# A change to a kernel

A Trainium2 kernel in raw Bass. Each change is traced through the code before it is run; then its result is given, and at the end why.

## The inputs

From the reference program:

~~~python
D_MODEL = 1024
BATCH = 1
SEQ = 512
DEPTH = 1
N_HEADS = 8
N_KV_GROUPS = 2
GROUP_SIZE = N_HEADS // N_KV_GROUPS
HEAD_DIM = 64
NSA_WIDTH = N_HEADS * HEAD_DIM
KV_WIDTH = N_KV_GROUPS * HEAD_DIM
CMP_STRIDE = 16
CMP_BLOCK = 2 * CMP_STRIDE
CMP_HIDDEN = 256
SEL_BLOCK = 64
SEL_PER_CMP = SEL_BLOCK // CMP_STRIDE
N_SELECT = 16
WINDOW = 512
Q_BLOCK = 128
LRU_WIDTH = 512
LRU_BLOCKS = 8
LRU_BLOCK_DIM = LRU_WIDTH // LRU_BLOCKS
CONV_WIDTH = 4
LRU_C = 8.0
N_BUCKETS = 32
MAX_DISTANCE = 128
N_BRANCHES = 2
EPS = 1e-6
NEG = -1e30
FORCE_SCORE = 1e9
IN_SIZES = (NSA_WIDTH, 6 * KV_WIDTH, NSA_WIDTH, 3 * N_HEADS, LRU_WIDTH, LRU_WIDTH, N_BRANCHES * D_MODEL)
D_IN = NSA_WIDTH + 6 * KV_WIDTH + NSA_WIDTH + 3 * N_HEADS + LRU_WIDTH + LRU_WIDTH + N_BRANCHES * D_MODEL
M_HEADS = 4
M_HEAD_DIM = 128
M_WIDTH = M_HEADS * M_HEAD_DIM
CHUNK = 64
D_HEADS = 4
D_HEAD_DIM = 64
D_V_DIM = 2 * D_HEAD_DIM
D_WIDTH = D_HEADS * D_V_DIM
ROPE_THETA = 500000.0
ROPE_DIM = D_HEAD_DIM // 4
def setup_inputs(seed=0):
    out = dict(first_inputs(seed))
    for name, value in second_inputs(seed + 1).items():
        if name != "x":
            out[name + "_2"] = value
    return out
def setup_inputs(seed=0):
    import zlib
    import numpy as np
    out = dict(_drawn_inputs(seed))
    spreads = {}
    factors = {'q_norm_gain': 7.312,
     'k_norm_gain': 5.484,
     'cmp_b1': 7.085,
     'lru_ba': 8.0,
     'lru_bx': 8.0,
     'norm1_w_2': 6.824,
     'b_igate_2': 64.0,
     'conv_b_2': 57.942,
     'mlstm_norm_w_2': 5.03,
     'q_norm_w_2': 8.0,
     'k_norm_w_2': 8.0,
     'lam_q1_2': 64.0,
     'lam_k1_2': 64.0,
     'lam_q2_2': 8.0,
     'lam_k2_2': 8.0,
     'subln_w_2': 4.897,
     'norm2_w_2': 2.866,
     'b_rg_2': 6.79,
     'b_re_2': 5.318}
    for name, (base, spread) in spreads.items():
        noise = np.random.default_rng([zlib.crc32(name.encode()), seed]).standard_normal(out[name].shape)
        drawn = base * np.exp(spread * noise) if base else spread * noise
        out[name] = __import__('jax').numpy.asarray(drawn.astype(out[name].dtype))
    for name, factor in factors.items():
        out[name] = (out[name] * factor).astype(out[name].dtype)
    return out
~~~

## The kernel

This version passes the check below. Parts that the changes do not touch are left out, as marked.

~~~python
import numpy as np
import concourse.bass as bass
from concourse import mybir
F32 = mybir.dt.float32
I32 = mybir.dt.int32
U32 = mybir.dt.uint32
ALU = mybir.AluOpType
ACT = mybir.ActivationFunctionType
AX = mybir.AxisListType
S, D = 512, 1024
NT = 4
NEG = -1e30
# ... lines 13 to 64 left out
    def __init__(self, sem, step=1):
        self.sem, self.step, self.n, self.values = sem, step, 0, {}
    def up(self, *name):
        self.n += self.step
        self.values[name] = self.n
        return self.sem, self.step
    def at(self, *name):
        return self.sem, self.values.get(name, 0)
# ... lines 73 to 75 left out
        self.free, self.filled = (free, n), (full, 1)
        self.full, self.read, self.out = (full, n + 1), (free, 1), (free, n + 1)
# ... lines 78 to 84 left out
    def take(self, lo, hi, *name):
        i = self.turn.get((lo, hi), lo)
        self.turn[lo, hi] = lo + (i + 1 - lo) % (hi - lo)
        u = self.uses[name] = Use(self.aps[i], self.fulls[i], self.frees[i], self.n[i])
        self.n[i] += 1
        return u
    def use(self, *name):
        return self.uses.get(name) or Use(self.aps[0], self.fulls[0], self.frees[0], 0)
# ... lines 93 to 95 left out
    def wait_ge(self, sem, value):
        if self.seen.get(str(sem), 0) < value:
            self.e.wait_ge(sem, value)
            self.seen[str(sem)] = value
# ... lines 100 to 102 left out
    def take(self, *a, **k):
        return self
# ... lines 105 to 114 left out
def build(nc, A, out, CD, COFF, CSMALL):
    counts = []
    def sig(*names, step=1):
        made = [Count(nc.alloc_semaphore(n), step) for n in names]
        counts.extend(made)
        return made if len(made) > 1 else made[0]
# ... lines 121 to 123 left out
    X = sbuf("X", NT * D)
    HT = sbuf("HT", 8 * S)
# ... lines 126 to 132 left out
    B = Banks([nc.alloc_psum_tensor(f"PS{i}", [128, 512], F32).ap() for i in range(8)],
              [nc.alloc_semaphore(f"bank{i}_full") for i in range(8)],
              [nc.alloc_semaphore(f"bank{i}_free") for i in range(8)])
# ... lines 136 to 144 left out
    xs = X.rearrange("p (i d) -> p i d", i=NT)
    hT = HT.rearrange("p (c t) -> p c t", c=8)
    ident, ones = k("ident"), k("ones")
    eps, one = k("eps"), k("one")
    def tile(i):
        return slice(i * 128, (i + 1) * 128)
    def wv(slot, kc, nw):
        return W[slot][:, 0:kc * nw].rearrange("p (c n) -> p c n", c=kc)
    def wsrc(w, n0, nw):
        return w.rearrange("(c p) n -> p c n", p=128)[:, :, n0:n0 + nw]
# ... lines 155 to 168 left out
    HS, HR = small(48), small(48)
# ... lines 170 to 173 left out
    KCT = small(31)
# ... lines 175 to 181 left out
    CSM, SC = small(8), small(248)
    NMASK = SC[:, 0:128]
    scv = SC.rearrange("p (h c) -> p h c", h=8)
# ... lines 185 to 212 left out
    QT = area(2048).rearrange("p (c t) -> p c t", c=4)
# ... lines 214 to 218 left out
    BC = area(4 * 248).rearrange("p (i h c) -> p i h c", i=4, h=8)
# ... lines 220 to 237 left out
    YT = QT
# ... lines 239 to 244 left out
    w1in, w2in = A["w_in"], A["w_in_2"][0]
# ... lines 246 to 284 left out
    half_t = [hT[:, 4 * a:4 * a + 4, 256 * b:256 * b + 256] for a in range(2) for b in range(2)]
# ... lines 286 to 336 left out
    x_in = sig(*[f"x{i}_in" for i in range(NT)], step=16)
# ... lines 338 to 343 left out
    ring = sig(*[f"ring{i}_in" for i in range(4)], step=16)
# ... lines 345 to 348 left out
    part_in = sig("ada_half0_in", "ada_half1_in", step=16)
    b1_in = sig("b1_in", step=16)
# ... lines 351 to 356 stand in the diff
    lru_act, lru_dve, gate_act = sig("lru_act", "lru_dve", "gate_act")
    sel_act, sel_dve = sig("sel_act", "sel_dve")
# ... lines 359 to 370 left out
    dmax_dve, dexp_act, diff_dve, hd_act = sig("dmax_dve", "dexp_act", "diff_dve", "hd_act")
    om_act, om_dve = sig("om_act", "om_dve")
# ... lines 373 to 379 stand in the diff
    def act_loads(act, wa):
        act.dma_start(K[:, 0:129], CD[:, 0:129]).then_inc(*consts_in.up())
# ... lines 382 to 421 left out
    def pe_norm(pe, wp):
        u = B.take(0, 8, "gain")
# ... lines 424 to 435 stand in the diff
            wp.wait_ge(*u.free)
            wp.wait_ge(*norm_dve.at("xn", i))
# ... lines 438 to 440 left out
    def act_norm(act, wa):
        def turned(i):
            u = B.use("xT", i, 1)
            wa.wait_ge(*B.use("gain").out)
            wa.wait_ge(*u.full)
# ... lines 446 to 451 stand in the diff
            wa.wait_ge(*norm_act.at("sum", i))
            wa.wait_ge(*consts_in.at())
            act.activation(RS[:, i:i + 1], SS[:, i:i + 1], ACT.Sqrt, bias=eps, scale=1.0 / D).then_inc(*norm_act.up("root", i))
            if i:
# ... lines 456 to 461 stand in the diff
        dve.tensor_copy(NGC, u.ap[:, 0:8]).then_inc(*u.read)
        def turned(i):
            u = B.use("xT", i, 0)
            wd.wait_ge(*B.use("gain").out)
            wd.wait_ge(*u.full)
            dve.tensor_tensor(hT[:, 0:4, tile(i)], u.ap.rearrange("p (c t) -> p c t", c=4), fv(NGC[:, 0:1], [[1, 4], [0, 128]]),
                              ALU.mult).then_inc(*u.read)
        for i in range(NT):
            wd.wait_ge(*norm_act.at("root", i))
            dve.reciprocal(RS[:, i:i + 1], RS[:, i:i + 1]).then_inc(*norm_dve.up("rs", i))
            wd.wait_ge(*norm_dve.at("rs", i))
            dve.tensor_scalar(xn1[:, i, :], xs[:, i, :], RS[:, i:i + 1], None, ALU.mult).then_inc(*norm_dve.up("xn", i))
# ... lines 474 to 482 stand in the diff
    def pe_line(pe, wp, lines):
        for j in lines:
            u = B.take(0, 8, "line", j)
            wp.wait_ge(*u.free)
            wp.wait_ge(*line_in.at())
            wp.wait_ge(*ones_set.at())
            pe.matmul(u.ap[0:8, :], REL[0:33, :], LM[0:33, j * 512:(j + 1) * 512], start=True, stop=True).then_inc(*u.filled)
    def dve_line(dve, wd, lines):
        for j in lines:
            u = B.use("line", j)
            wd.wait_ge(*u.full)
            dve.tensor_copy(LINE[0:8, j * 512:(j + 1) * 512], u.ap[0:8, :]).then_inc(*u.read)
# ... lines 495 to 504 left out
    def pe_bias(pe, wp):
# ... lines 506 to 511 left out
        for i in range(NT):
            u = B.take(0, 8, "bc", i)
# ... lines 514 to 517 left out
    def pe_cols(pe, wp):
        u = B.take(0, 8, "cols")
        wp.wait_ge(*u.free)
        wp.wait_ge(*rows_in.at())
        pe.transpose(u.ap[:, 0:nA], ROWA[0:nA, :], ident[0:nA, 0:nA])
        pe.transpose(u.ap[:, 128:128 + nB], ROWB[0:nB, :], ident[0:nB, 0:nB]).then_inc(*u.filled)
    def act_bias(act, wa):
# ... lines 525 to 529 left out
        for i in range(NT):
            u = B.use("bc", i)
            wa.wait_ge(*u.full)
            act.activation(BC[:, i].rearrange("p h c -> p (h c)"), u.ap[:, 0:248], ACT.Copy).then_inc(*u.read)
    def dve_cols(dve, wd):
        wd.wait_ge(*more_in.at())
        u = B.use("cols")
        wd.wait_ge(*u.full)
# ... lines 538 to 544 stand in the diff
        sp.dma_start(wv(2, 8, 512), wsrc(w1in, 1816, 512)).then_inc(*ring[2].up("u"))
    def pe_tokens(pe, wp, name, slot, nw, tiles=range(NT)):
        for i in tiles:
            u = B.take(0, 8, name, i)
            wp.wait_ge(*u.free)
            wp.wait_ge(*ring[slot].at(name))
            wait_hT(wp, i)
# ... lines 552 to 563 stand in the diff
            u = B.use("q", i)
            wa.wait_ge(*u.full)
            wa.wait_ge(*B.use("bc", 3).full)
            act.activation(QR[:, i, :].rearrange("p (r g d) -> p g r d", r=4, g=2),
                           u.ap.rearrange("p (g r d) -> p g r d", g=2, r=4), ACT.Copy).then_inc(*u.read)
    def act_kw(act, wa, tiles):
        for i in tiles:
            u = B.use("kw", i)
            wa.wait_ge(*u.full)
            act.activation(KV[:, i, 256:512], u.ap[:, 0:256], ACT.Copy)
            act.activation(SG[:, i, :], u.ap[:, 256:280], ACT.Copy).then_inc(*u.read)
    def act_headnorm(act, wa):
# ... lines 576 to 578 left out
        wa.wait_ge(*B.use("kw", 3).out)
# ... lines 580 to 584 left out
        act.activation(HR, HS, ACT.Sqrt, bias=eps, scale=1.0 / 64).then_inc(*hn_act.up("root"))
    def dve_headnorm(dve, wd):
        wd.wait_ge(*hn_act.at("q"))
        dve.tensor_reduce(HS[:, 0:32], SQ.rearrange("p (n d) -> p n d", d=64), AX.X, ALU.add)
        for j in range(2):
            wd.wait_ge(*hn_act.at("k", j))
            dve.tensor_reduce(HS[:, 32 + 8 * j:40 + 8 * j], GBC[:, 512 * j:512 * j + 512].rearrange("p (n d) -> p n d", d=64),
                              AX.X, ALU.add).then_inc(*hn_dve.up("sum", j))
        wd.wait_ge(*hn_act.at("root"))
# ... lines 594 to 609 left out
    def pe_u(pe, wp, ms):
        for m in ms:
# ... lines 612 to 614 left out
            for c in range(8):
                t = pe.matmul(u.ap, wv(2, 8, 512)[:, c, tile(m)], hT[:, c, :], start=c == 0, stop=c == 7)
# ... lines 617 to 624 left out
    def dve_clear(dve, wd):
        wd.wait_ge(*B.use("xT", 3, 1).out)
# ... lines 627 to 642 left out
    def pe_blocks(pe, wp):
        for kk in range(2):
            for g in range(2):
                u = B.take(0, 8, "st", kk, g)
                wp.wait_ge(*u.free)
                wp.wait_ge(*B.use("kv", 3).out)
# ... lines 649 to 666 left out
    def dve_st(dve, wd):
        wd.wait_ge(*B.use("cols").out)
        for kk in range(2):
            dve.memset(ST[kk][:, :, 62:64], 0.0).then_inc(*hn_dve.up("pad", kk))
            for g in range(2):
                u = B.use("st", kk, g)
                wd.wait_ge(*u.full)
                for h in range(2):
                    pr = slice(64 * h, 64 * h + 64)
                    t = dve.tensor_tensor(ST[kk][pr, :, g * 31:(g + 1) * 31], fv(u.ap[pr, h:h + 1], [[2, 16], [16, 31]]),
                                          fv(ca["pe"][pr, 16 * kk:16 * kk + 1], [[1, 16], [0, 31]]), ALU.add)
                t.then_inc(*u.read)
    def act_turns(act, wa):
        wa.wait_ge(*hn_dve.at("qg"))
        wa.wait_ge(*ada_dve.at(EARLY - 1, 7))
        for r in range(4):
            u = B.use("qT", r)
            wa.wait_ge(*u.full)
            act.activation(QT[:, r, :], u.ap, ACT.Identity, scale=QG).then_inc(*u.read)
# ... lines 686 to 698 left out
    def sp_cmp(sp, ws):
        for kk in range(2):
            if kk:
                sp_early(sp, ws, range(0, 5))
            ws.wait_ge(*B.use(("kv", "q")[kk], 3).full)
# ... lines 704 to 752 left out
    def act_cmp(act, wa):
# ... lines 754 to 756 left out
        act.activation(CR[0:31, :], CS[0:31, :], ACT.Sqrt, bias=eps[0:31], scale=1.0 / 64).then_inc(*cmp_act.up("root"))
    def dve_cmp(dve, wd):
# ... lines 759 to 764 left out
        wd.wait_ge(*cmp_act.at("root"))
# ... lines 766 to 781 left out
    def act_gates(act, wa):
        u = B.use("kcT")
        wa.wait_ge(*u.full)
        act.activation(KCT, u.ap[:, 0:31], ACT.Identity, scale=ca["kg"][:, 0:1]).then_inc(*u.read)
# ... lines 786 to 792 left out
        wa.wait_ge(*B.use("kw", 3).out)
# ... lines 794 to 799 left out
    def act_scalars(act, wa):
        wa.wait_ge(*B.use("cols").out)
        act.activation(L1, ca["lam"], ACT.Exp, scale=-1.0).then_inc(*spl_act.up("exp"))
        wa.wait_ge(*spl_dve.at("one"))
        act.activation(L3, L2, ACT.Ln).then_inc(*spl_act.up("ln"))
        wa.wait_ge(*rope_dve.at("angle"))
        act.activation(SIN, RD, ACT.Sin).then_inc(*rope_act.up("sin"))
        act.activation(SH, RD, ACT.Sin, scale=0.5).then_inc(*rope_act.up("half"))
        wa.wait_ge(*rope_dve.at("dots"))
        act.activation(LV[0:1, 0:2], LV[0:1, 0:2], ACT.Exp).then_inc(*rope_act.up("lam"))
    def dve_scalars(dve, wd):
# ... lines 811 to 847 left out
        turn("lv", dve.tensor_tensor(LV[0:1, 2:3], LV[0:1, 1:2], LV[0:1, 0:1], ALU.subtract))
# ... lines 849 to 854 left out
    ATT_PARTS = 16
# ... lines 856 to 858 left out
    def sp_attention(sp, ws):
        sp_early(sp, ws, range(5, EARLY))
        ws.wait_ge(*B.use("kw", 3).full)
        for r in range(4):
            for g in range(2):
                n = 128 * r + 64 * g
                sp.dma_start(wv(3, 8, 512)[:, :, n:n + 64],
                             wsrc(w1in, 1280 + 256 * g + 64 * r, 64)).then_inc(*ring[3].up("gn"))
        ws.wait_ge(*B.use("hid").full)
        sp.dma_start(wv(1, 8, 512), wsrc(w1in, 2328, 512)).then_inc(*ring[1].up("gl"))
        ws.wait_ge(*B.use("u", 3).full)
        sp.dma_start(wv(2, 8, 512), wsrc(w1in, 2840, 512)).then_inc(*ring[2].up("ga", 0))
        ws.wait_ge(*B.use("gn", 3).full)
        sp.dma_start(wv(3, 8, 512), wsrc(w1in, 3352, 512)).then_inc(*ring[3].up("ga", 1))
    def pe_gate(pe, wp, name, slot, m, quarter):
# ... lines 874 to 877 left out
        w = wv(slot, 8, 512)
        for c in (2 * quarter, 2 * quarter + 1):
            t = pe.matmul(u.ap, w[:, c, tile(m)], hT[:, c, :], start=c == 0, stop=c == 7)
        if quarter == 3:
            t.then_inc(*u.filled)
    def pe_compressed(pe, wp, i, x):
# ... lines 884 to 898 stand in the diff
            wp.wait_ge(*sel_dve.at("p", i))
            for h4 in range(4):
                t = pe.transpose(u.ap[0:31, tile(h4)], scv[:, 4 * (ph - 3) + h4, :], ident)
            t.then_inc(*u.filled)
    def pe_values(pe, wp, p):
# ... lines 904 to 909 left out
        if p % 8 == 4:
            wp.wait_ge(*B.use("ct", i, 1).out)
            wp.wait_ge(*B.use("cmp", 1).out)
            for g in range(2):
                gr = slice(64 * g, 64 * g + 64)
                pe.matmul(u.ap[gr, :], VC[0:31, gr], PCT[g][0:31, :], start=False, stop=False)
        for j in range(i + 1):
            for g in range(2):
                gr = slice(64 * g, 64 * g + 64)
# ... lines 919 to 922 left out
    def pe_ada(pe, wp, p):
        kind, quarter = divmod(PARTS[p], 4)
        a = ada_sum(p)
        u = B.take(0, 8, "ada", p) if p < EARLY else B.take(6, 7, "ada", p) if p < ATT_PARTS else B.take(6, 8, "ada", p)
        wp.wait_ge(*u.free)
        wp.wait_ge(*ada_dve.at(p, 7))
        if kind in (2, 5):
            wp.wait_ge(*bars_dve.at(p))
            pe.matmul(u.ap[:, 0:256], ones, a, start=True, stop=True).then_inc(*u.filled)
        else:
            for j in range(2):
                t = pe.matmul(u.ap[:, j:j + 1], a[:, tile(j)], ones[:, 0:1], start=True, stop=True)
            t.then_inc(*u.filled)
    PARTS = [nb for kind in (0, 1, 3, 4, 2, 5) for nb in range(4 * kind, 4 * kind + 4)]
    def pe_attention(pe, wp):
        for step in range(STEPS):
            p, r = ada_at(step)
            if r == 2 and EARLY < p <= ATT_PARTS:
                pe_ada(pe, wp, p - 1)
# ... lines 942 to 949 left out
            if step < NU and step % 2 == 0:
# ... lines 951 to 956 left out
                for g in range(2):
                    gr = slice(64 * g, 64 * g + 64)
                    pe.matmul(u[g].ap[:, 0:n], QT[gr, r, tile(i)], KT[gr, br, 0:n], start=True, stop=True).then_inc(*u[g].filled)
# ... lines 960 to 980 left out
    def act_lru(act, wa, step):
# ... lines 982 to 989 left out
        if step == 12:
            wa.wait_ge(*lru_dve.at("t", 3))
            act.activation(glf, glf, ACT.Sqrt, scale=2.0).then_inc(*lru_act.up("root"))
# ... lines 993 to 995 left out
    def dve_lru(dve, wd, step):
# ... lines 997 to 1009 left out
        if 13 <= step < 17:
# ... lines 1011 to 1014 left out
            wd.wait_ge(*lru_act.at("root"))
# ... lines 1016 to 1043 left out
            act.activation((IG1, RG)[half][:, x // 4, :], u.ap, ACT.Copy).then_inc(*u.read)
    def dve_compressed(dve, wd, i, x):
# ... lines 1046 to 1059 stand in the diff
            wd.wait_ge(*sel_dve.at("max", i))
            dve.tensor_tensor(scv, scv, fv(CSM, [[1, 8], [0, 31]]), ALU.subtract).then_inc(*sel_dve.up("sub", i))
        if ph == 2:
            wd.wait_ge(*sel_act.at("exp", i))
            dve.tensor_reduce(CSM, scv, AX.X, ALU.add).then_inc(*sel_dve.up("sum", i))
# ... lines 1065 to 1069 left out
            dve.tensor_tensor(scv, scv, fv(k("maskc")[:, i * 31:i * 31 + 1], [[0, 8], [1, 31]]), ALU.mult).then_inc(*sel_dve.up("mask", i))
            wd.wait_ge(*sel_dve.at("mask", i))
            dve.tensor_tensor(scv, scv, fv(CSM, [[1, 8], [0, 31]]), ALU.mult).then_inc(*sel_dve.up("p", i))
    def act_compressed(act, wa, i, x):
        ph = x - 4
        if i == NT:
            return
        if ph == 1:
            wa.wait_ge(*sel_dve.at("sub", i))
            act.activation(SC, SC, ACT.Exp, scale=-1.0).then_inc(*sel_act.up("exp", i))
        if 2 < ph < 5:
            u = B.use("ct", i, ph - 3)
            wa.wait_ge(*u.full)
            wa.wait_ge(*(av_pe.at(8 * i - 4) if i else B.use("hid").full))
            act.activation(PCT[ph - 3][0:31, :], u.ap[0:31, :], ACT.Copy).then_inc(*u.read)
    def act_attention(act, wa):
        for step in range(STEPS):
# ... lines 1087 to 1110 left out
    def pool_attention(pool, wg):
        wada = A["w_ada_2"][0].rearrange("(c p) n -> p c n", p=128)
        for step in range(NU + 2):
            p, half = divmod(step - 34, 4)
            p += EARLY
            if EARLY <= p < ATT_PARTS and half in (0, 2):
# ... lines 1117 to 1125 left out
    EADA = [glf.rearrange("p (c n) -> p c n", c=8), QT.rearrange("p c t -> p (c t)").rearrange("p (c n) -> p c n", c=8)]
    EACC = KT.rearrange("p b t -> p (b t)")
    def ada_sum(p):
        if p < EARLY:
            return EACC[:, 256 * (p % 4):256 * (p % 4) + 256]
        return ACC[p % 2] if p < ATT_PARTS else (ACC + [TY[:, 0:256]])[(p - ATT_PARTS + 2) % 3]
    def dve_ada(dve, wd, p, lo, hi):
        a = ada_sum(p)
        s = ada_stage(p)
        wt = EADA[p % 2] if p < EARLY else STAGE[s].rearrange("p (c n) -> p c n", c=8)
        for c in range(lo, hi):
            if p < EARLY:
                wd.wait_ge(*early_ada_in[p % 2].at(p))
            elif c % 4 == 0:
                wd.wait_ge(*(part_in[c // 4].at(p) if p < ATT_PARTS else stage_in[s].at(p)))
            if c == 0:
                if p < 4:
                    wd.wait_ge(*B.use("xT", 3, 1).full)
                elif p < EARLY:
                    wd.wait_ge(*B.use("ada", p - 4).full)
                elif p < EARLY + 2:
                    wd.wait_ge(*av_pe.at(12))
                elif p == ATT_PARTS:
                    wd.wait_ge(*B.use("acc", 3).full)
                else:
                    wd.wait_ge(*B.use("ada", p - 2 if p < ATT_PARTS else p - 3).full)
                dve.tensor_scalar(a, wt[:, 0, :], ca["c2"][:, 0:1], None, ALU.mult).then_inc(*ada_dve.up(p, 0))
            else:
                wd.wait_ge(*ada_dve.at(p, c - 1))
                dve.scalar_tensor_tensor(out=a, in0=wt[:, c, :], scalar=ca["c2"][:, c:c + 1], in1=a,
                                         op0=ALU.mult, op1=ALU.add).then_inc(*ada_dve.up(p, c))
        kind, quarter = divmod(PARTS[p], 4)
        if hi == 8 and kind in (2, 5):
            r = slice(32 * (kind // 3), 32 * (kind // 3) + 1)
            wd.wait_ge(*bars_in.at())
            wd.wait_ge(*ada_dve.at(p, 7))
            dve.tensor_tensor(a[r, :], a[r, :], BAR[r, 256 * quarter:256 * quarter + 256], ALU.add).then_inc(*bars_dve.up(p))
    def ada_stage(p):
        return 0 if p < ATT_PARTS else 2 + p % 2
    def dve_mod(dve, wd, p):
        kind, quarter = divmod(PARTS[p], 4)
        u = B.use("ada", p)
        if kind in (2, 5):
            o0 = (kind // 3) * 1024 + quarter * 256
            wd.wait_ge(*sg_act.at("ga", 0))
            wd.wait_ge(*u.full)
            dve.tensor_copy(GBC[:, o0:o0 + 256], u.ap[:, 0:256]).then_inc(*u.read)
        else:
            kx = {0: 0, 1: 1, 3: 2, 4: 3}[kind]
            wd.wait_ge(*u.full)
            dve.tensor_tensor(MODC[:, kx, 2 * quarter:2 * quarter + 2], u.ap[:, 0:2], cb["bada"][:, 2 * PARTS[p]:2 * PARTS[p] + 2],
                              ALU.add).then_inc(*u.read)
    def dve_attention(dve, wd):
        for step in range(STEPS):
            p, r = ada_at(step)
            if r == 3 and EARLY < p <= ATT_PARTS:
                dve_mod(dve, wd, p - 1)
            if EARLY <= p < ATT_PARTS:
                dve_ada(dve, wd, p, 2 * r, 2 * r + 2)
# ... lines 1185 to 1230 left out
    def sp_merge1(sp, ws):
        wada = A["w_ada_2"][0].rearrange("(c p) n -> p c n", p=128)
        ws.wait_ge(*lru_dve.at("t", 3))
        for g in range(2):
            sp.dma_start(wv(0, 4, 1024)[64 * g:64 * g + 64],
                         A["w_proj_a"][256 * g:256 * g + 256, :].rearrange("(r d) n -> d r n", d=64)).then_inc(*ring[0].up("pa"))
        ws.wait_ge(*B.use("gl", 3).full)
        sp.dma_start(wv(1, 4, 1024), wsrc(A["w_proj_b"], 0, 1024)).then_inc(*ring[1].up("pb"))
        for half in range(2):
            ws.wait_ge(*B.use(("ga0", "ga1")[half], 3).full)
            sp.dma_start(wv(2 + half, 8, 512), wsrc(w1in, 3864 + 512 * half, 512)).then_inc(*ring[2 + half].up("gb", half))
        for p in range(ATT_PARTS, 24):
            s = ada_stage(p)
            if p == ATT_PARTS:
                ws.wait_ge(*B.use("acc", 3).full)
            elif p == ATT_PARTS + 1:
                ws.wait_ge(*gate7_pool.at("S", 4))
                ws.wait_ge(*B.use("g7", 2, 1).full)
                sp.dma_start(wv(2, 8, 512), wsrc(A["w_out"], 0, 512)).then_inc(*ring[2].up("wo", 0))
# ... lines 1250 to 1254 left out
            if p == ATT_PARTS + 1:
                ws.wait_ge(*B.use("g7", 4, 1).full)
                sp.dma_start(wv(3, 8, 512), wsrc(A["w_out"], 512, 512)).then_inc(*ring[3].up("wo", 1))
                for i in range(NT):
                    sp.dma_start(xs[:, i, :], A["x"][0, tile(i), :]).then_inc(*x_again[i].up())
    def pool_gate7(pool, wg):
# ... lines 1261 to 1263 left out
        wg.wait_ge(*B.use("xT", 3, 0).out)
        wg.wait_ge(*B.use("xT", 3, 1).out)
        b11, b12, b21, b22 = half_t
        for i, (a, b) in enumerate(((b12, b11), (b22, TS[0]), (b22, b12), (b21, TS[1]))):
            step(("T", i + 1), pool.tensor_tensor(TS[i], a, b, ALU.subtract))
    def pool_gate7_weights(pool, wg):
# ... lines 1270 to 1274 left out
        wg.wait_ge(*ring[2].at("gb", 0))
        wg.wait_ge(*ring[3].at("gb", 1))
        wg.wait_ge(*max_dve.at("max", NU - 1))
        step(("S", 1), pool.tensor_tensor(s1, a21, a22, ALU.add))
        wg.wait_ge(*ada_dve.at(ATT_PARTS - 1, 7))
        step(("S", 2), pool.tensor_tensor(s2, s1, a11, ALU.subtract))
        step(("S", 3), pool.tensor_tensor(a21, a11, a21, ALU.subtract))
        wg.wait_ge(*B.use("acc", 3).out)
        step(("S", 4), pool.tensor_tensor(s4, a12, s2, ALU.subtract))
    def half_rows(slot):
        w = wv(slot, 8, 512)
        return w[:, 0:4, :], w[:, 4:8, :]
    def pe_gate7(pe, wp, x, pair):
# ... lines 1288 to 1290 left out
        s, t, lo, hi = {1: (a11, b11, 0, 2), 2: (a12, b21, 2 + 5 * pair, 3 + 5 * pair), 6: (s2, TS[1], 3, 5), 5: (s1, TS[0], 0, 6),
                        7: (a21, TS[2], 0, 6), 4: (a22, TS[3], 0, 6), 3: (s4, b22, 0, 6)}[x]
# ... lines 1293 to 1299 stand in the diff
            wp.wait_ge(*gate7_pool.at("S", {6: 2, 5: 1, 3: 4, 7: 3}[x]))
        for h in range(2):
            for c in range(4):
                m = pe.matmul(u.ap[:, 256 * h:256 * h + 256], s[:, c, tile(2 * pair + h)], t[:, c, :], start=c == 0, stop=c == 3)
        m.then_inc(*u.filled)
# ... lines 1305 to 1318 stand in the diff
            wp.wait_ge(*ring[1].at("pb"))
            wp.wait_ge(*lru_dve.at("y", 3))
            for c in range(4):
                t = pe.matmul(u.ap, wv(1, 4, 1024)[:, c, tile(m)], UC[:, c, :], start=c == 0, stop=c == 3)
            t.then_inc(*u.filled)
            if n in ADA_B:
                pe_ada(pe, wp, ADA_B[n])
        for m in range(8):
# ... lines 1327 to 1330 left out
            for c in range(4):
                t = pe.matmul(u.ap, wv(0, 4, 1024)[:, c, tile(m)], YT[:, c, :], start=c == 0, stop=c == 3)
            t.then_inc(*u.filled)
            if m in ADA_A:
                pe_ada(pe, wp, ADA_A[m])
    def act_merge1(act, wa):
# ... lines 1337 to 1340 left out
        def gate(a, b, pair):
            v = quarters[2 * a + b][:, 2 * pair:2 * pair + 2]
            act.activation(v, v, ACT.Sigmoid).then_inc(*sg_act.up("gb", a, b, pair))
# ... lines 1344 to 1366 left out
    def dve_gate7(dve, wd, x):
        c11, c12, c21, c22 = quarters
        for pair in range(2):
            r = slice(2 * pair, 2 * pair + 2)
# ... lines 1371 to 1394 left out
    def dve_merge1(dve, wd):
        dve_gate7(dve, wd, 6)
        dve_gate7(dve, wd, 2)
        dve_mod(dve, wd, ATT_PARTS - 1)
        dve_gate7(dve, wd, 5)
        dve_ada(dve, wd, 16, 0, 8)
# ... lines 1401 to 1407 stand in the diff
            wd.wait_ge(*u.full)
            for b in range(2):
                wd.wait_ge(*sg_act.at("gb", a, b, q // 2))
            dve.tensor_tensor(MT1[:, m, :], u.ap, MT1[:, m, :], ALU.mult).then_inc(*u.read)
            if n - 1 in ADA_B:
                dve_mod(dve, wd, ADA_B[n - 1])
            if n in CHAIN_B:
                dve_ada(dve, wd, CHAIN_B[n], 0, 8)
        for m in range(8):
# ... lines 1417 to 1420 left out
            g = (GL, RG)[half][:, mh, :]
            dve.tensor_tensor(g, u.ap, g, ALU.mult).then_inc(*u.read)
            wd.wait_ge(*u.out)
            wd.wait_ge(*B.use("pb", m).out)
            dve.tensor_tensor(MT1[:, m, :], MT1[:, m, :], g, ALU.add).then_inc(*mt_dve.up("m", m))
            if m - 1 in ADA_A:
                dve_mod(dve, wd, ADA_A[m - 1])
            if m in CHAIN_A:
                dve_ada(dve, wd, CHAIN_A[m], 0, 8)
        for kx, nm in ((1, "n1"), (3, "n2")):
# ... lines 1431 to 1442 left out
    def act_out(act, wa, name, xn, i, summed):
        wa.wait_ge(*summed)
        act.activation(xn[:, i, :], xs[:, i, :], ACT.Square, accum_out=SS[:, i:i + 1]).then_inc(*on_act.up(name, "sum", i))
        wa.wait_ge(*on_act.at(name, "sum", i))
        act.activation(RS[:, i:i + 1], SS[:, i:i + 1], ACT.Sqrt, bias=eps, scale=1.0 / D).then_inc(*on_act.up(name, "root", i))
    def act_turn_x(act, wa, name, kx, i):
# ... lines 1449 to 1451 left out
        for c4 in range(4):
            c = 4 + c4
            t = act.activation(hT[:, c, tile(i)], u.ap[:, tile(c4)], ACT.Identity,
                               scale=MODC[:, kx + 1, c:c + 1], bias=MODC[:, kx, c:c + 1])
        t.then_inc(*u.read)
    def dve_norm_x(dve, wd, name, xn, i):
        wd.wait_ge(*on_act.at(name, "root", i))
        dve.reciprocal(RS[:, i:i + 1], RS[:, i:i + 1]).then_inc(*on_dve.up(name, "rs", i))
        wd.wait_ge(*on_dve.at(name, "rs", i))
        dve.tensor_scalar(xn[:, i, :], xs[:, i, :], RS[:, i:i + 1], None, ALU.mult).then_inc(*on_dve.up(name, "xn", i))
    def dve_turn_x(dve, wd, name, kx, i):
# ... lines 1463 to 1465 left out
        for c4 in range(4):
            t = dve.tensor_scalar(hT[:, c4, tile(i)], u.ap[:, tile(c4)], MODC[:, kx + 1, c4:c4 + 1], MODC[:, kx, c4:c4 + 1],
                                  ALU.mult, ALU.add)
        t.then_inc(*u.read)
    def pool_out7(pool, wg):
# ... lines 1471 to 1480 left out
        step(("S", 2), pool.tensor_tensor(s2, s1, a11, ALU.subtract))
        wg.wait_ge(*B.use("g7", 3, 1).full)
        step(("S", 3), pool.tensor_tensor(a21, a11, a21, ALU.subtract))
        wg.wait_ge(*mt_dve.at("m", 3))
        step(("T", 1), pool.tensor_tensor(OT[0], b12, b11, ALU.subtract))
        wg.wait_ge(*mt_dve.at("m", 7))
        step(("T", 2), pool.tensor_tensor(OT[1], b22, OT[0], ALU.subtract))
        step(("T", 3), pool.tensor_tensor(OT[2], b22, b12, ALU.subtract))
        step(("T", 4), pool.tensor_tensor(OT[3], b21, OT[1], ALU.subtract))
        step(("S", 4), pool.tensor_tensor(s4, a12, s2, ALU.subtract))
        for j in range(2):
            wg.wait_ge(*x_again[2 + j].at())
            wg.wait_ge(*B.use("wo", 6, j).out)
            xv = xs[:, 2 + j, 0:512]
            step(("c12", j), pool.tensor_tensor(xv, xv, OU[0][:, j, :], ALU.add))
        for j in range(2):
            wg.wait_ge(*B.use("wo", 7, j).out)
            xv = xs[:, 2 + j, 512:1024]
# ... lines 1499 to 1544 left out
    def dve_out7(dve, wd, x, j):
        u = B.use("wo", x, j)
        x11, x12, x21, x22 = (xs[:, 2 * b + j, 512 * a:512 * a + 512] for a in range(2) for b in range(2))
# ... lines 1548 to 1590 left out
    def sp_block2(sp, ws):
        ws.wait_ge(*B.use("pa", 7).full)
        sp.dma_start(WIQ.rearrange("p (c n) -> p c n", c=8), wsrc(w2in, 2048, 520)).then_inc(*ring[0].up("qd"))
        ws.wait_ge(*B.use("wo", 2, 1).full)
        ws.wait_ge(*out7_pool.at("S", 4))
        sp.dma_start(wv(2, 8, 512), wsrc(w2in, 2568, 512)).then_inc(*ring[2].up("kd"))
        ws.wait_ge(*B.use("wo", 4, 1).full)
        sp.dma_start(wv(3, 8, 512), wsrc(w2in, 0, 512)).then_inc(*ring[3].up("cm0"))
# ... lines 1599 to 1602 left out
        sp.dma_start(wv(2, 8, 512), wsrc(w2in, 512, 512)).then_inc(*ring[2].up("cm1"))
        sp.dma_start(wv(1, 8, 512), wsrc(w2in, 1024, 512)).then_inc(*ring[1].up("va"))
        ws.wait_ge(*B.use("cm0", 4).full)
        sp.dma_start(wv(3, 8, 512), wsrc(w2in, 1536, 512)).then_inc(*ring[3].up("om"))
        ws.wait_ge(*B.use("cm1", 4).full)
        sp.dma_start(wv(2, 8, 512), wsrc(w2in, 3080, 512)).then_inc(*ring[2].up("vd"))
    def sp_spill(sp, ws, i):
        ws.wait_ge(*B.use("wo", 4 if i < 2 else 3, i % 2).out)
        sp.dma_start(xd[tile(i), :], xs[:, i, :]).then_inc(*x_spilled[i].up())
# ... lines 1612 to 1614 left out
    def half_w(slot):
        w = wv(slot, 8, 512)
# ... lines 1617 to 1715 left out
    def pe_tokens2(pe, wp, name, slot, i, lo=0, hi=8):
# ... lines 1717 to 1828 left out
    def act_root(act, wa, n):
        wa.wait_ge(*rot_dve.at("sum", n))
        act.activation(HR2, HS2, ACT.Sqrt, bias=eps, scale=1.0 / 64).then_inc(*rot_act.up("root", n))
# ... lines 1832 to 1834 left out
    def dve_rotate(dve, wd, n):
# ... lines 1836 to 1840 left out
        wd.wait_ge(*rot_act.at("root", n))
# ... lines 1842 to 1852 left out
    def dve_gates2(dve, wd):
# ... lines 1854 to 1857 left out
        dve.tensor_tensor(LF, TA, TB_, ALU.subtract).then_inc(*if_dve.up("lf"))
# ... lines 1859 to 1861 left out
        for j in range(4):
            cs = slice(128 * j, 512)
            if j:
                wd.wait_ge(*if_dve.at("ra", j - 1))
            dve.tensor_tensor_scan(CUM[:, cs], ONE4[:, cs], LF[:, cs], 0.0, ALU.mult, ALU.add).then_inc(*if_dve.up("cum", j))
            wd.wait_ge(*if_dve.at("cum", j))
            dve.tensor_tensor(CI[:, tile(j)], IG[:, tile(j)], CUM[:, tile(j)], ALU.subtract).then_inc(*if_dve.up("ci", j))
            dve.tensor_tensor(RA[j][0:4, cs], CUM[:, cs], MR[:, cs], ALU.subtract).then_inc(*if_dve.up("ra", j))
# ... lines 1870 to 2018 left out
    def act_om(act, wa, step):
        if step == 0:
            wa.wait_ge(*hm_act.at(3, 3))
            act.activation(HR3[:, 0:16], HS3[:, 0:16], ACT.Sqrt, bias=eps, scale=1.0 / 128).then_inc(*om_act.up("root"))
# ... lines 2023 to 2031 left out
    def dve_om_root(dve, wd):
        wd.wait_ge(*om_act.at("root"))
# ... lines 2034 to 2054 left out
    def pe_diff(pe, wp):
        for step in range(ND + 3):
            if step < ND:
                i, h = DUNITS[step]
                n = (i + 1) * 128
                for m in range(2):
                    pr = slice(64 * m, 64 * m + 64)
# ... lines 2062 to 2064 left out
                    pe.matmul(u.ap[:, 0:n], QDT[pr, h, tile(i)], KDT[pr, h, 0:n], start=True, stop=True).then_inc(*u.filled)
# ... lines 2066 to 2086 left out
        for step in range(ND + 3):
# ... lines 2088 to 2130 left out
        for step in range(ND + 3):
# ... lines 2132 to 2170 left out
    def sp_merge2(sp, ws):
        ws.wait_ge(*B.use("va", 4).full)
        ws.wait_ge(*qk_dve.at(7, 3))
        sp.dma_start(wv(0, 4, 1024), wsrc(A["w_br_m_2"][0], 0, 1024)).then_inc(*ring[0].up("pm"))
        sp.dma_start(wv(1, 4, 1024), wsrc(A["w_br_d_2"][0], 0, 1024)).then_inc(*ring[1].up("pd"))
        for part in range(4):
# ... lines 2177 to 2181 left out
            for n, g0 in enumerate((3592, 4616)):
                sp.dma_start(w[:, n], wsrc(w2in, g0 + 256 * part, 256)).then_inc(*ring[2 + part % 2].up("g2", part))
        for n in range(2):
            ws.wait_ge(*B.use("prod", 2 + n, 1, 4).full)
            if n:
                for i in range(NT):
                    ws.wait_ge(*x_spilled[i].at())
                    sp.dma_start(xs[:, i, :], xd[tile(i), :]).then_inc(*x_back[i].up())
            sp.dma_start(wv(2 + n, 8, 512), wsrc(A["w_out_2"][0], 512 * n, 512)).then_inc(*ring[2 + n].up("wo2", n))
# ... lines 2191 to 2514 left out
    def act_out2(act, wa):
        for i in range(NT):
            act_square(act, wa, i, 0)
        for i in range(NT):
# ... lines 2519 to 2525 left out
            act.activation(XN[:, i, :], xs[:, i, :], ACT.Copy, scale=RS[:, i:i + 1]).then_inc(*on_act.up("xn3", i))
# ... lines 2527 to 2622 left out
    def bc(a, n):
# ... lines 2624 to 2701 left out
    def sp_expert(sp, ws, m, halves=(0, 1)):
# ... lines 2703 to 2724 left out
    def sp_residual(sp, ws, half):
        ws.wait_ge(*res_dve.at(2 * half + 1, 1))
        sp.dma_start(out[0].rearrange("(i p) d -> p i d", p=128)[:, 2 * half:2 * half + 2],
                     xs[:, 2 * half:2 * half + 2]).then_inc(*x_out[half].up())
# ... lines 2729 to 2805 left out
    def pe_gate_up(pe, wp, e):
# ... lines 2807 to 2811 left out
        if e in (0, NP - 2, NP - 1):
            for n in range(2):
# ... lines 2814 to 2818 left out
                for c in range(8):
                    if c == 4:
                        wp.wait_ge(*B.use("xg", e, 1).out)
                    for half in range(2):
                        r = slice(64 * half, 64 * half + 64)
# ... lines 2824 to 2827 left out
        elif e < NP:
            wp.wait_ge(*exp_in[3 * e % NE].at(3 * e))
            wp.wait_ge(*exp_in[(3 * e + 1) % NE].at(3 * e + 1))
            for c in range(8):
                for half in range(2):
                    r = slice(64 * half, 64 * half + 64)
# ... lines 2834 to 2842 left out
    def pe_down(pe, wp, e):
        m = 3 * e + 2 if e < NP else 3 * NP + 2 * (e - NP) + 1
        for n in range(2):
# ... lines 2846 to 2849 left out
            for c in range(2):
                if e < NP:
                    for half in range(2):
                        r = slice(64 * half, 64 * half + 64)
# ... lines 2854 to 2938 left out
    def dve_further(dve, wd):
# ... lines 2940 to 2947 left out
        then("base", dve.tensor_tensor(BASE, XE, XT, ALU.subtract))
# ... lines 2949 to 3030 left out
            wg.wait_ge(*yo_out[n].at(NP - 2 + n))
# ... lines 3032 to 3048 stand in the diff
        pe_u(pe, wp, (0,))
        pe_turn_hidden(pe, wp)
        pe_ada(pe, wp, 6)
        pe_u(pe, wp, (1,))
        pe_cmp(pe, wp)
        pe_ada(pe, wp, 7)
# ... lines 3055 to 3071 left out
            pe_tiles(pe, wp, NP, NTILE)
    def scalar_program(act):
# ... lines 3074 to 3085 stand in the diff
        act_turn_hidden(act, wa)
        act_u(act, wa, (1,))
# ... lines 3088 to 3104 left out
            act_tiles(act, wa, NP, NTILE)
    def vector_program(dve):
# ... lines 3107 to 3115 stand in the diff
                dve_mod(dve, wd, p - 2)
        dve_headnorm(dve, wd)
        dve_ada(dve, wd, 7, 0, 8)
        dve_mod(dve, wd, 5)
        dve_conv(dve, wd, (0,))
        dve_mod(dve, wd, 6)
        dve_conv(dve, wd, (1,))
        dve_cmp(dve, wd)
        dve_mod(dve, wd, 7)
# ... lines 3125 to 3161 left out
def program(nc, shapes):
    table, off, n = constants()
    A = {}
    for name in NAMES:
        shape, dt = shapes[name]
        A[name] = nc.dram_tensor(f"in_{name}", shape, dt, kind="ExternalInput").ap()
# ... lines 3168 to 3183 left out
~~~

## The check

Each version is built for the chip and then run in the instruction-level simulator with its race detector on. The run must end, and the outputs must be finite and agree with the reference within bounds. A version can fail by a data race, a semaphore race, a deadlock, NaN or inf, wrong values, a read of memory that it has not written, or a refusal by the build. The simulator fills memory that was never written with NaN and refuses most reads of bytes that still belong to an earlier tile.

## Change 1, to the kernel above

~~~diff
--- before.py
+++ after.py
@@ -351,6 +351,7 @@
     stage_in = sig(*[f"stage{i}_in" for i in range(4)], step=16)
     xg_in = sig(*[f"xg{i}_in" for i in range(4)], step=16)
     yo_out = sig(*[f"yo{i}_out" for i in range(2)], step=16)
+    kv_late_in = sig("kv_second_half_in", step=16)
     ones_set, norm_act, norm_dve = sig("ones_set", "norm_act", "norm_dve")
     hn_act, hn_dve, conv_dve, cmp_act, cmp_dve = sig("hn_act", "hn_dve", "conv_dve", "cmp_act", "cmp_dve")
     spl_act, spl_dve, rope_act, rope_dve = sig("spl_act", "spl_dve", "rope_act", "rope_dve")
@@ -373,7 +374,12 @@
     rt_act, rt_dve = sig("rt_act", "rt_dve")
     moe_act, more_dve, first_pe = sig("moe_act", "more_dve", "first_gates_pe")
     def sp_x(sp, ws):
-        for i in range(NT):
+        for i in range(2):
+            sp.dma_start(xs[:, i, :], A["x"][0, tile(i), :]).then_inc(*x_in[i].up())
+        w = wv(0, 8, 512)
+        sp.dma_start(w[:, 0:4], wsrc(w1in, 512, 512)[:, 0:4]).then_inc(*ring[0].up("kv"))
+        sp.dma_start(w[:, 4:8], wsrc(w1in, 512, 512)[:, 4:8]).then_inc(*kv_late_in.up())
+        for i in range(2, NT):
             sp.dma_start(xs[:, i, :], A["x"][0, tile(i), :]).then_inc(*x_in[i].up())
         sp.dma_start(MISC[:, 0:256], CD[:, CSMALL + 2048:CSMALL + 2304]).then_inc(*more_in.up())
         sp.dma_start(K[:, 129:CSMALL], CD[:, 129:CSMALL]).then_inc(*more_in.up())
@@ -424,12 +430,24 @@
         wp.wait_ge(*gain_in.at())
         wp.wait_ge(*consts_in.at())
         pe.transpose(u.ap[:, 0:8], NG[0:8, :], ident[0:8, 0:8]).then_inc(*u.filled)
-        pe_line(pe, wp, (0, 1))
         pe_xT(pe, wp, 0)
         pe_xT(pe, wp, 1)
-        pe_line(pe, wp, (2, 3))
+        pe_line(pe, wp, range(4))
+        pe_kv(pe, wp, (0,))
         pe_xT(pe, wp, 2)
         pe_xT(pe, wp, 3)
+        pe_cols(pe, wp)
+    def pe_kv(pe, wp, tiles):
+        w = wv(0, 8, 512)
+        for i in tiles:
+            u = B.take(0, 8, "kv", i)
+            wp.wait_ge(*u.free)
+            for c in range(8):
+                if c % 4 == 0:
+                    wp.wait_ge(*(kv_late_in.at() if c else ring[0].at("kv")))
+                    wp.wait_ge(*B.use("xT", i, c // 4).out)
+                t = pe.matmul(u.ap, hT[:, c, tile(i)], w[:, c, :], start=c == 0, stop=c == 7)
+            t.then_inc(*u.filled)
     def pe_xT(pe, wp, i):
         for q in range(2):
             u = B.take(0, 8, "xT", i, q)
@@ -446,6 +464,8 @@
             for c4 in range(4):
                 t = act.activation(hT[:, 4 + c4, tile(i)], u.ap[:, tile(c4)], ACT.Identity, scale=NGC[:, 4 + c4:5 + c4])
             t.then_inc(*u.read)
+        wa.wait_ge(*ones_set.at("root"))
+        act.activation(HS[:, 1:2], HS[:, 0:1], ACT.Sqrt)
         for i in range(NT):
             wa.wait_ge(*x_in[i].at())
             act.activation(xn1[:, i, :], xs[:, i, :], ACT.Square, accum_out=SS[:, i:i + 1]).then_inc(*norm_act.up("sum", i))
@@ -456,6 +476,7 @@
                 turned(i - 1)
         turned(3)
     def dve_norm(dve, wd):
+        dve.memset(HS[:, 0:1], 1.0).then_inc(*ones_set.up("root"))
         dve.memset(REL[32:33, :], 1.0).then_inc(*ones_set.up())
         u = B.use("gain")
         wd.wait_ge(*u.full)
@@ -474,9 +495,8 @@
             if i:
                 turned(i - 1)
             if i == 1:
-                dve_line(dve, wd, (0, 1))
+                dve_line(dve, wd, range(4))
         turned(3)
-        dve_line(dve, wd, (2, 3))
     def wait_hT(w, i):
         w.wait_ge(*B.use("xT", i, 0).out)
         w.wait_ge(*B.use("xT", i, 1).out)
@@ -538,7 +558,6 @@
         dve.tensor_copy(COLA[:, 0:nA], u.ap[:, 0:nA])
         dve.tensor_copy(COLB[:, 0:nB], u.ap[:, 128:128 + nB]).then_inc(*u.read)
     def sp_kvq(sp, ws):
-        sp.dma_start(wv(0, 8, 512), wsrc(w1in, 512, 512)).then_inc(*ring[0].up("kv"))
         sp.dma_start(wv(3, 8, 280)[:, :, 0:256], wsrc(w1in, 1024, 256)).then_inc(*ring[3].up("kw"))
         sp.dma_start(wv(3, 8, 280)[:, :, 256:280], wsrc(w1in, 1792, 24)).then_inc(*ring[3].up("kw"))
         sp.dma_start(wv(1, 8, 512), wsrc(w1in, 0, 512)).then_inc(*ring[1].up("q"))
@@ -552,12 +571,11 @@
             for c in range(8):
                 t = pe.matmul(u.ap[:, 0:nw], hT[:, c, tile(i)], wv(slot, 8, nw)[:, c, :], start=c == 0, stop=c == 7)
             t.then_inc(*u.filled)
-    def act_kv(act, wa):
-        for i in range(NT):
+    def act_kv(act, wa, tiles):
+        for i in tiles:
             u = B.use("kv", i)
             wa.wait_ge(*u.full)
             act.activation(KVD[:, i], fv(u.ap, [[64, 4], [0, 2], [1, 64]]), ACT.Copy)
-            wa.wait_ge(*B.use("xT", 3, 0).out)
             act.activation(KV[:, i, 0:256], u.ap[:, 256:512], ACT.Copy).then_inc(*u.read)
     def act_q(act, wa):
         for i in range(NT):
@@ -884,15 +902,18 @@
         ph = x - 4
         if i == NT:
             return
-        if 0 <= ph < 2:
-            pr = slice(64 * ph, 64 * ph + 64)
-            u = B.take(6, 7, "cs", i, ph)
-            wp.wait_ge(*u.free)
+        if ph == 0:
+            u = [B.take(6, 7, "cs", i, 0), B.take(0, 3, "cs", i, 1)]
+            wp.wait_ge(*u[0].free)
+            wp.wait_ge(*u[1].free)
             wp.wait_ge(*B.use("qT", 3).out)
             wp.wait_ge(*B.use("kcT").out)
             for r in range(4):
-                t = pe.matmul(u.ap[:, r * 31:(r + 1) * 31], QT[pr, r, tile(i)], KCT[pr, :], start=True, stop=True)
-            t.then_inc(*u.filled)
+                for g in range(2):
+                    pr = slice(64 * g, 64 * g + 64)
+                    t = pe.matmul(u[g].ap[:, r * 31:(r + 1) * 31], QT[pr, r, tile(i)], KCT[pr, :], start=True, stop=True)
+                    if r == 3:
+                        t.then_inc(*u[g].filled)
         elif 2 < ph < 5:
             u = B.take(6, 7, "ct", i, ph - 3)
             wp.wait_ge(*u.free)
@@ -1046,14 +1067,15 @@
         ph = x - 4
         if i == NT:
             return
-        if 0 <= ph < 2:
-            u = B.use("cs", i, ph)
-            if i:
-                wd.wait_ge(*B.use("ct", i - 1, 1).full)
-            wd.wait_ge(*B.use("bc", 3).out)
-            wd.wait_ge(*u.full)
-            dve.tensor_tensor(scv[:, 4 * ph:4 * ph + 4], u.ap[:, 0:124].rearrange("p (h c) -> p h c", h=4),
-                              BC[:, i, 4 * ph:4 * ph + 4], ALU.subtract).then_inc(*u.read)
+        if ph == 0:
+            for g in range(2):
+                u = B.use("cs", i, g)
+                if i:
+                    wd.wait_ge(*B.use("ct", i - 1, 1).full)
+                wd.wait_ge(*B.use("bc", 3).out)
+                wd.wait_ge(*u.full)
+                dve.tensor_tensor(scv[:, 4 * g:4 * g + 4], u.ap[:, 0:124].rearrange("p (h c) -> p h c", h=4),
+                                  BC[:, i, 4 * g:4 * g + 4], ALU.subtract).then_inc(*u.read)
         if ph == 1:
             wd.wait_ge(*B.use("cs", i, 1).out)
             dve.tensor_reduce(CSM, scv, AX.X, ALU.min).then_inc(*sel_dve.up("max", i))
@@ -1293,7 +1315,8 @@
         u = B.take(lo, hi, "g7", x, pair)
         wp.wait_ge(*u.free)
         wp.wait_ge(*ring[2].at("gb", 0))
-        wp.wait_ge(*ring[3].at("gb", 1))
+        if x == 4:
+            wp.wait_ge(*ring[3].at("gb", 1))
         if x in (6, 5, 7, 4):
             wp.wait_ge(*gate7_pool.at("T", {5: 1, 6: 2, 7: 3, 4: 4}[x]))
         if x in (6, 5, 3, 7):
@@ -1305,14 +1328,14 @@
     def pair_of(u):
         return u.ap.rearrange("p (m t) -> p m t", m=2)
     ORDER_B = (4, 5, 6, 7, 0, 1, 2, 3)
-    CHAIN_B, CHAIN_A = {0: 18, 2: 19, 4: 20, 6: 21}, {0: 22, 2: 23}
-    ADA_B, ADA_A = {0: 16, 1: 17, 2: 18, 4: 19, 6: 20}, {0: 21, 2: 22, 4: 23}
+    CHAIN_B, CHAIN_A = {0: 19, 3: 20, 6: 21}, {1: 22, 3: 23}
+    ADA_B, ADA_A = {1: 18, 4: 19, 7: 20}, {2: 21, 4: 22, 6: 23}
     def pe_merge1(pe, wp):
         for x in (6, 5, 7, 4, 3):
             for pair in range(2):
                 pe_gate7(pe, wp, x, pair)
-            if x == 6:
-                pe_ada(pe, wp, ATT_PARTS - 1)
+            if x in (6, 4, 3):
+                pe_ada(pe, wp, {6: 15, 4: 16, 3: 17}[x])
         for n, m in enumerate(ORDER_B):
             u = B.take(0, 6, "pb", m)
             wp.wait_ge(*u.free)
@@ -1401,7 +1424,10 @@
         dve_gate7(dve, wd, 7)
         dve_gate7(dve, wd, 4)
         dve_ada(dve, wd, 17, 0, 8)
+        dve_mod(dve, wd, 16)
         dve_gate7(dve, wd, 3)
+        dve_ada(dve, wd, 18, 0, 8)
+        dve_mod(dve, wd, 17)
         for n, m in enumerate(ORDER_B):
             a, q = divmod(m, 4)
             u = B.use("pb", m)
@@ -3032,17 +3058,17 @@
     def tensor_program(pe):
         wp = Waits(pe)
         pe_norm(pe, wp)
-        pe_tokens(pe, wp, "kv", 0, 512)
-        pe_tokens(pe, wp, "kw", 3, 280, (0,))
-        pe_cols(pe, wp)
+        pe_kv(pe, wp, (1, 2, 3))
+        pe_tokens(pe, wp, "kw", 3, 280, (0, 1))
         pe_blocks(pe, wp)
         pe_bias(pe, wp)
         pe_tokens(pe, wp, "q", 1, 512, (0, 1, 2))
         pe_ada(pe, wp, 0)
         pe_tokens(pe, wp, "q", 1, 512, (3,))
-        for i in (1, 2, 3):
+        for i in (1, 2):
             pe_ada(pe, wp, i)
-            pe_tokens(pe, wp, "kw", 3, 280, (i,))
+            pe_tokens(pe, wp, "kw", 3, 280, (i + 1,))
+        pe_ada(pe, wp, 3)
         pe_ada(pe, wp, 4)
         pe_hidden(pe, wp)
         pe_ada(pe, wp, 5)
@@ -3074,12 +3100,13 @@
         wa = Waits(act)
         act_loads(act, wa)
         act_norm(act, wa)
-        act_kv(act, wa)
-        act_kw(act, wa, (0,))
+        act_kv(act, wa, (0,))
+        act_scalars(act, wa)
+        act_kv(act, wa, (1, 2, 3))
+        act_kw(act, wa, (0, 1))
         act_bias(act, wa)
-        act_scalars(act, wa)
         act_q(act, wa)
-        act_kw(act, wa, (1, 2, 3))
+        act_kw(act, wa, (2, 3))
         act_headnorm(act, wa)
         act_hidden(act, wa)
         act_u(act, wa, (0,))
@@ -3107,9 +3134,9 @@
         wd = Waits(dve)
         dve_norm(dve, wd)
         dve_cols(dve, wd)
-        dve_st(dve, wd)
         dve_scalars(dve, wd)
         dve_clear(dve, wd)
+        dve_st(dve, wd)
         for p in range(7):
             dve_ada(dve, wd, p, 0, 8)
             if p > 1:
~~~

### Trace

1. Hunks in order.
 - `kv_late_in`: one new DMA semaphore.
 - `sp_x`: the kv weight load (slot 0) moves between the x tiles, split into c 0:4 and 4:8.
 - `pe_norm`/`pe_kv`: lines 0..3 after `xT` 1, kv tile 0 before `xT` 2, cols at the end.
 - `act_norm`/`dve_norm`: memset of `HS[:, 0:1]`, then a Sqrt into `HS[:, 1:2]`; all four line copies at i == 1.
 - `sp_kvq`: loses the kv load.
 - `act_kv`: takes tiles, loses the wait on `xT` 3,0.
 - `pe_compressed`/`dve_compressed`: both cs groups at ph 0, banks (6,7) and (0,3).
 - `pe_gate7`: the wait on `ring[3]` "gb",1 only for x == 4.
 - `CHAIN_*`, `ADA_*`, `pe_merge1`, `dve_merge1`: a new schedule for ada parts 16 to 23.
 - Tensor, scalar and vector programs: kw, scalars, clear and st reordered.

2. Are both kv halves waited for? `pe_kv` waits `ring[0].at("kv")` and `xT` i,0 `.out` at c = 0, then `kv_late_in.at()` and `xT` i,1 `.out` at c = 4. Each half has its own semaphore, waited for at its full 16. Weights 0:4 and 4:8 match the c ranges. This closes.

3. Does the front of the PE hang? Banks in order: gain 0, xT00 1, xT01 2, xT10 3, xT11 4, lines 5, 6, 7, 0, kv0 1, xT20 2, xT21 3, xT30 4, xT31 5, cols 6, kv1 7, kv2 0, kv3 1, kw0 2, kw1 3, st 4 to 7. kv0 needs xT00 read (DVE `turned(0)` at i = 1). xT20 needs xT01 read (ACT at i = 1). xT31 needs line 0 read (DVE at i = 1, after `turned(0)`). The lines are issued after xT 1, which needs only xn 1. kv3 needs kv0 read by `act_kv(0)`. No cycle appears.

4. HS scratch: the memset increments `ones_set` to 1, the REL memset to 2. ACT waits `at("root")` = 1; PE waits `at()` = 2. Both increments come from DVE in queue order. `dve_headnorm` rewrites HS only after `hn_act.at("q")`, a later ACT increment, and the Trainium skill's VectorE and ScalarE queues are strict FIFO. The column read was written first. Closes.

5. The dropped wait in `act_kv`: ACT reaches it after `turned(3)`, which waits `xT` 3,1 full, so every transpose that reads xn1 is done. What remains unordered is DVE `turned(2)` and `turned(3)`, writing `hT[:, 0:4, tile(2)]` and `hT[:, 0:4, tile(3)]`. Storage of KV is left out, so an alias cannot be excluded, but none is printed.

6. Scalars ahead of st: ACT waits `cols` `.out` after kv0. DVE reads cols directly after `dve_norm`, then enters `dve_scalars`. PE reaches cols without kv0's read (bank 6 held line 1). Then `act_kv((1, 2, 3))` runs and feeds `kv` 3 `.out` to `pe_blocks`, then `dve_st`. The printed waits make no cycle; the body of `dve_clear` is left out.

7. Do the cs matmuls collide? g = 0 uses partitions 0:64 into bank 6, g = 1 uses 64:128 into a bank of 0..2. Two row tiles go to different banks, as the PSUM page of the Trainium skill requires. DVE reads both at ph 0 and ph 1 waits `cs` i,1 `.out`, a later DVE increment than that of `cs` i,0. The score takes of the attention loop are left out, so sharing of banks 0..2 is not fully checked.

8. Gate7 waits: x = 2 uses a12 (slot 2, still waited). x = 6, 5, 7, 3 wait on gate7 S counts, which Pool raises after waiting both rings. x = 4 reads a22 in slot 3 and keeps its wait. Closes.

9. Ada accumulators: index (p − 14) % 3 gives 16→2, 17→0, 18→1, 19→2. `dve_ada(18)` waits `ada` 15 full (PE after x = 6), and `dve_ada(19)` waits `ada` 16 full (PE after x = 4). DVE `dve_mod(16)` before g7 3 waits for PE ada 16 after x = 4, needing DVE ada 16: done. `dve_mod(17)` waits for PE ada 17 after x = 3, needing DVE ada 17: done. These close.

10. Is every PE ada matched by a `dve_mod`? PE: `if n in ADA_B: pe_ada(...)` with `ADA_B = {1: 18, 4: 19, 7: 20}` runs 18 at n = 1, 19 at n = 4, 20 at n = 7. DVE: `if n - 1 in ADA_B: dve_mod(...)` for n = 0..7, so n − 1 runs −1..6. n = 2 gives mod 18, n = 5 mod 19; key 7 would need n = 8, which does not occur. The old table's last key was 6, met at n = 7.

11. Could mod 20 come elsewhere? In the A loop `m - 1 in ADA_A` with {2, 4, 6} gives 21 at m = 3, 22 at m = 5, 23 at m = 7. The explicit calls in `dve_merge1` are 15, 16 and 17. Lines 1417-1420 must set `half`, `mh` and `u` and wait; they are unchanged, and in the passing version an extra mod 20 there would have read that bank a second time. So `dve_mod(20)` is gone.

12. Consequence: parts from 16 on take from `B.take(6, 8, ...)`, alternating: 16 on 6, 17 on 7, 18 on 6, 19 on 7, 20 on 6, 21 on 7, 22 on 6 (if the rotation begins at 7, the parity swaps and 20 and 22 still share). `pe_ada(22)` does `wp.wait_ge(*u.free)`, whose value counts one read per earlier use of that bank, ada 20 included. The only `then_inc(*u.read)` for ada 20 sits in `dve_mod(20)`. The semaphore stays one short, so PE stops at m = 4 of the A loop.

13. DVE at that moment: m = 3 finishes mod 21 and ada 23 (which waits `ada` 20 full, already met). m = 4 needs `pa` 4, which PE filled before ada 22. m = 5 waits `pa` 5, which PE never issues. ACT and later PE work depend on these. Nothing else can raise that bank's free count.

14. Weighing: the missing read of part 20 is certain on every schedule. `GBC[:, 1024:1280]` would also lack its gate, but the run stops before that value is used. The hidden aliases of steps 5 and 7 are only possible faults, with no printed line behind them. The forecast is a hang, with PE waiting on the free semaphore of the bank that ada 20 holds.

Verdict before the run: it deadlocks (chance of passing: 3 in 100).

### Result

The version deadlocked.

~~~text
DeadlockException: Deadlock detected!
simulate(): machine quiescent with 21 timeline(s) still parked — deadlock:
  core 0 I-1520: parked on SemWait { wait: SyncWait { sync_type: semaphore, id: 114, ant_name: Some("bank6_free"), wait_mode: sem_ge_imm, wait_value: Some(32), wait_reg: None }, receive_overhead_ns: 12 }
  core 0 I-4948: parked on SemWait { wait: SyncWait { sync_type: semaphore, id: 199, ant_name: Some("mt_dve"), wait_mode: sem_ge_imm, wait_value: Some(8), wait_reg: None }, receive_overhead_ns: 4 }
  core 0 I-7040: parked on SemWait { wait: SyncWait { sync_type: semaphore, id: 103, ant_name: Some("bank3_full"), wait_mode: sem_ge_imm, wait_value: Some(46), wait_reg: None }, receive_overhead_ns: 7 }
  core 0 I-9238: parked on SemWait { wait: SyncWait { sync_type: semaphore, id: 199, ant_name: Some("mt_dve"), wait_mode: sem_ge_imm, wait_value: Some(8), wait_reg: None }, receive_overhead_ns: 35 }
[cut]
~~~

## Trying a fix

Steps 10 to 12 found this: part 20's bank is never read. The message agrees: I-1520 waits for `bank6_free` to reach 32, so even parts sit on bank 6 and `pe_ada(22)` is likely the parked wait; the `mt_dve` waits for 8 follow. The message is cut. Key 6 restores `dve_mod(20)` at n = 7.

~~~diff
--- before.py
+++ after.py
@@ -1330,5 +1330,5 @@
     ORDER_B = (4, 5, 6, 7, 0, 1, 2, 3)
     CHAIN_B, CHAIN_A = {0: 19, 3: 20, 6: 21}, {1: 22, 3: 23}
-    ADA_B, ADA_A = {1: 18, 4: 19, 7: 20}, {2: 21, 4: 22, 6: 23}
+    ADA_B, ADA_A = {1: 18, 4: 19, 6: 20}, {2: 21, 4: 22, 6: 23}
     def pe_merge1(pe, wp):
         for x in (6, 5, 7, 4, 3):
~~~

`pe_ada(20)` now follows n = 6 and `dve_mod(20)` falls at n = 7, so bank 6 gets its missing read before part 22. The earlier place closes no cycle: `dve_ada(20)` ends at n = 3 and `dve_mod(18)` frees bank 6 at n = 2, both needing only earlier PE work. The number of takes is unchanged. The remaining risk is a race over left-out storage, such as KV, or a later fault that the hang hid. Chance of passing: 83 in 100.

The patched version passed the check.

The run confirms that key 6 cures the hang and that nothing behind it fails the check; the patched version was not run on a chip. It adds no wait but those inside the restored `dve_mod(20)`, and it keeps the rest of the new schedule. It gives up one trip between `dve_ada(20)` and `pe_ada(20)`. Bank 6 for the even parts and I-1520 as `pe_ada(22)` rest on left-out takes and were read from the message.

## Why change 1 failed

Each use of a bank needs one read increment before the bank's next use: this comes from the code, where `wp.wait_ge(*u.free)` counts one read per earlier use. Before the change the last key of `ADA_B` was 6, so its reader still had a trip, `n` = 7. A chip would hang too: the Trainium skill's page "Debugging Trainium Hangs" lists unsatisfiable semaphore waits as a cause (not run).

The trace in hindsight. The forecast was right. Step 10 decided it: key 7 "would need n = 8, which does not occur". Step 11 ruled out another reader, in part by inference because lines 1417-1420 are left out, and step 12 followed the missing read to the free wait. Step 8 rested on left-out definitions of a12 and a22, step 5 on the unseen storage of KV, step 6 on the body of `dve_clear`, and step 7 on unseen takes of banks 0 to 2. The patched version keeps all those lines, so the simulator found no fault in them; that settles nothing about the chip.

To carry over. When a table schedules a producer at trip `n` and its reader one trip later, through `n - 1`, check that the last key still has a following trip or an explicit read after the loop; otherwise the bank's next user waits for ever.
